# A change to a kernel

A Trainium2 kernel in raw Bass. Each change is traced through the code before it is run; then its result is given, and at the end why.

## The inputs

From the reference program:

~~~python
D_MODEL = 1024
BATCH = 1
SEQ = 512
DEPTH = 2
CHUNK = 64
N_META = 16
META_PAD = CHUNK - N_META
N_A_LAYERS = DEPTH // 2
N_B_LAYERS = DEPTH - N_A_LAYERS
ROPE_THETA = 10000.0
NORM_EPS = 1e-6
NEG_INF = -1e30
RET_HEADS = 4
RET_QK_DIM = D_MODEL // RET_HEADS
RET_V_DIM = 2 * RET_QK_DIM
RET_QK_WIDTH = RET_HEADS * RET_QK_DIM
RET_VAL_WIDTH = RET_HEADS * RET_V_DIM
RET_IN_WIDTH = 2 * RET_QK_WIDTH + 2 * RET_VAL_WIDTH
SWA_HEAD_DIM = 64
SWA_Q_HEADS = D_MODEL // SWA_HEAD_DIM
SWA_KV_HEADS = 4
SWA_GROUP = SWA_Q_HEADS // SWA_KV_HEADS
SWA_WINDOW = 128
WINDOW_CHUNKS = SWA_WINDOW // CHUNK
KV_WIDTH = SWA_KV_HEADS * SWA_HEAD_DIM
N_GROUPS = 4
EXPERTS_PER_GROUP = 4
N_EXPERTS = N_GROUPS * EXPERTS_PER_GROUP
EXPERT_FF = 256
TOP_K_INNER = 2
kernel_name = "yoco_retention_swa_sink_hier_moe"
_drawn_inputs = setup_inputs
def setup_inputs(seed: int = 0) -> dict:
    key = jax.random.key(seed)
    ks = jax.random.split(key, 24)
    f32 = jnp.float32
    def nrm(k, shape, fan_in):
        return jax.random.normal(k, shape, f32) * (fan_in ** -0.5)
    def gain(k, shape):
        return 1.0 + 0.02 * jax.random.normal(k, shape, f32)
    return {
        "x": jax.random.normal(ks[0], (BATCH, SEQ, D_MODEL), f32),
        "meta_tokens": jax.random.normal(ks[1], (N_META, D_MODEL), f32),
        "ret_norm": gain(ks[2], (N_A_LAYERS, D_MODEL)),
        "ret_w_in": nrm(ks[3], (N_A_LAYERS, D_MODEL, RET_IN_WIDTH), D_MODEL),
        "ret_w_out": nrm(ks[4], (N_A_LAYERS, RET_VAL_WIDTH, D_MODEL), RET_VAL_WIDTH),
        "kv_norm": gain(ks[5], (D_MODEL,)),
        "kv_w": nrm(ks[6], (D_MODEL, 2 * KV_WIDTH), D_MODEL),
        "kv_b": 0.02 * jax.random.normal(ks[7], (2 * KV_WIDTH,), f32),
        "swa_norm": gain(ks[8], (N_B_LAYERS, D_MODEL)),
        "swa_w_q": nrm(ks[9], (N_B_LAYERS, D_MODEL, SWA_Q_HEADS * SWA_HEAD_DIM), D_MODEL),
        "swa_b_q": 0.02 * jax.random.normal(ks[10], (N_B_LAYERS, SWA_Q_HEADS * SWA_HEAD_DIM), f32),
        "swa_sinks": 0.5 * jax.random.normal(ks[11], (N_B_LAYERS, SWA_Q_HEADS), f32),
        "swa_w_o": nrm(ks[12], (N_B_LAYERS, SWA_Q_HEADS * SWA_HEAD_DIM, D_MODEL), SWA_Q_HEADS * SWA_HEAD_DIM),
        "swa_b_o": 0.02 * jax.random.normal(ks[13], (N_B_LAYERS, D_MODEL), f32),
        "moe_norm": gain(ks[14], (DEPTH, D_MODEL)),
        "moe_w_group": nrm(ks[15], (DEPTH, D_MODEL, N_GROUPS), D_MODEL),
        "moe_w_router": nrm(ks[16], (DEPTH, D_MODEL, N_EXPERTS), D_MODEL),
        "moe_w_gate": nrm(ks[17], (DEPTH, N_EXPERTS, D_MODEL, EXPERT_FF), D_MODEL),
        "moe_w_up": nrm(ks[18], (DEPTH, N_EXPERTS, D_MODEL, EXPERT_FF), D_MODEL),
        "moe_w_down": nrm(ks[19], (DEPTH, N_EXPERTS, EXPERT_FF, D_MODEL), EXPERT_FF),
        "final_norm": gain(ks[20], (D_MODEL,)),
    }
def setup_inputs(seed=0):
    import zlib
    import numpy as np
    out = dict(_drawn_inputs(seed))
    spreads = {}
    factors = {'kv_norm': 6.954,
     'swa_norm': 7.414,
     'swa_b_q': 5.684,
     'swa_sinks': 8.0,
     'final_norm': 8.7,
     'kv_b': 3.83,
     'swa_b_o': 8.0}
    for name, (base, spread) in spreads.items():
        noise = np.random.default_rng([zlib.crc32(name.encode()), seed]).standard_normal(out[name].shape)
        drawn = base * np.exp(spread * noise) if base else spread * noise
        out[name] = __import__('jax').numpy.asarray(drawn.astype(out[name].dtype))
    for name, factor in factors.items():
        out[name] = (out[name] * factor).astype(out[name].dtype)
    return out
~~~

## The kernel

This version passes the check below. Parts that the changes do not touch are left out, as marked.

~~~python
import numpy as np
from contextlib import ExitStack
import concourse.bass as bass
from concourse import mybir
D = 1024
KT = D // 128
SEQ, N_META, CHUNK = 512, 16, 64
POS = N_META + SEQ
NT = SEQ // 128
META = NT
HALF = POS // 2
HEADS, QK, VD = 4, 256, 512
KV_HEADS, HD = 4, 64
# ... lines 14 to 17 left out
BLK = 128
# ... lines 19 to 71 left out
class Fills:
    def __init__(self, full, free):
        self.full, self.free = full, free
        self.total = [0] * 8
        self.at = {}
# ... lines 77 to 85 left out
    def bank(self, name):
        return self.at[name][0]
    def wait_free(self, eng, name, i=0):
        b, n, per = self.at[name]
        if n or not isinstance(i, int):
            eng.wait_ge(self.free[b], i * per + n)
    def wait_full(self, eng, name, i=0):
        b, n, per = self.at[name]
        eng.wait_ge(self.full[b], i * per + (n + 1))
    def wait_read(self, eng, name, i=0):
        b, n, per = self.at[name]
        eng.wait_ge(self.free[b], i * per + (n + 1))
class Steps:
    def __init__(self, eng, sem):
        self.eng, self.sem, self.n, self.i, self.per, self.off = eng, sem, 0, None, 0, 0
# ... lines 101 to 107 left out
    def done(self, ins):
        ins.then_inc(self.sem, 1)
# ... lines 110 to 113 left out
    def wait(self):
        self.eng.wait_ge(self.sem, self.count())
# ... lines 116 to 118 left out
def build(nc, a, out):
    F, I, R = mybir.dt.float32, mybir.dt.int32, mybir.dt.float32r
# ... lines 121 to 123 left out
    with ctx:
        def sem(name):
            return ctx.enter_context(nc.semaphore(name))
        def sb(name, shape, dt=F):
            return ctx.enter_context(nc.sbuf_tensor(name, shape, dt))
        def col0(t):
            return 0 if t == META else N_META + 128 * t
# ... lines 131 to 133 left out
        ident, ones, mean512, tri = (con[:, c:c + 128] for c in (C_ID, C_ONE, C_512, C_TRI))
# ... lines 135 to 141 left out
        ps = ctx.enter_context(nc.psum_tensor("ps", [128, 8, 512], F))
# ... lines 143 to 146 left out
        with ExitStack() as first:
            ring, xT, arena = (first.enter_context(nc.sbuf_tensor(n, shape, F)) for n, shape in shared)
# ... lines 149 to 167 left out
        cv = Carve()
        ret_xn = cv(5, D)
        cv.at = 0
# ... lines 171 to 178 left out
        assert VALUES - ROPE == (KT + 2) * POS
        v_tm = cv(5, VD)
        s_meta, s_t = cv(POS), cv(NT, 512)
        gate = cv(4, POS)
        o_fm, sq = cv(4, POS), cv(4, POS)
        o_pairs = s_t.rearrange("p a b -> p (a b)")[:, 0:2 * POS].rearrange("p (a b) -> p a b", a=2)
# ... lines 185 to 187 left out
        ret_junk = s_t.rearrange("p a b -> p (a b)")[:, 0:D]
# ... lines 189 to 195 left out
        cv = Carve()
        down = cv(RING, 2, D)
        xg = cv(RING, D)
        xgT = cv(RING, KT, 128)
        yo = cv(RING, D)
        moe_junk = [arena[:, VALUES + KT * 512:VALUES + KT * 512 + D], arena[:, cv.at:cv.at + D]]
        cv.at = 5 * D + KT * POS
        gat = cv(5, 2, D)
        next_junk = arena[:, cv.at:cv.at + D]
        th, hid1, hid = cv(RING, FF), cv(FF), cv(RING, FF)
        hidT = cv(2, 128)
        lg = cv(5, 20)
        small = cv(2200)
        xn = cv(5, D)
# ... lines 210 to 225 stand in the diff
        fo = cv(NT, D)
        fin_g = cv(D)
        slot_rows = nc.dram_tensor("slot_rows", (SLOTS, D), F).ap()
        slot_out = nc.dram_tensor("slot_out", (SLOTS, D), F).ap()
        full = [sem(f"bank_full{b}") for b in range(8)]
        free = [sem(f"bank_free{b}") for b in range(8)]
        fl = Fills(full, free)
        w_in = [sem(f"weights_in{s}") for s in range(RING)]
        x_in = [sem(f"x_in_{t}") for t in range(5)]
        piece_in = [[sem(f"w_piece_in{n}_{m}") for m in range(4)] for n in range(2)]
        hi_made, lo_made, x_hi_made, x_lo_made, y_hi_made, y_split = (sem(n) for n in (
            "w_hi_made", "w_lo_made", "x_hi_made", "x_lo_made", "y_hi_made", "y_split"))
        o_summed, sq_summed = sem("outputs_summed"), sem("squares_summed")
        s_const, s_zero, s_zeroed, s_rt, s_gains = (sem(n) for n in (
            "const_in", "zero_made", "slots_zeroed", "ret_tables_in", "gains_in"))
        TILES5 = [META, 0, 1, 2, 3]
        MOE_TILES = [[0, 1, 2, 3, META], [0, 1, 2, 3]]
        A, B, C, E = 0, 2, 4, 6
        def norm_plan(tag, tiles):
            fl.phase([(f"{tag}{t}", 2 * (n % 4)) for n, t in enumerate(tiles)])
        norm_plan("n0_", TILES5)
        def head_plan(z, rounds):
            names = ("Q1", "Q2", "K1", "K2", "MU", "V01", "V23", "V4", "SM", "S01", "S23", "VAR",
                     "G0", "G1", "G2", "G3", "O0", "O1", "O2", "O3")
            fl.phase([(x + z, (A, B, C, E)[n % 4]) for n, x in enumerate(names)
# ... lines 251 to 257 left out
        def moe_plan(l):
            norm_plan(f"m{l}_", MOE_TILES[l])
# ... lines 260 to 266 left out
        moe_plan(0)
        norm_plan("n1_", TILES5)
        t_norm1 = list(fl.total)
        fl.phase([(f"KV{t}", n) for n, t in enumerate(TILES5)])
        fl.phase([("Qa0", 6), ("Qb0", 7)])
        fl.phase([(f"KT{t}", (5, 0, 1, 2, 3)[n]) for n, t in enumerate(TILES5)])
        t_kv = list(fl.total)
        plan = [("QT0", 0)]
        for t in range(NT):
# ... lines 276 to 285 stand in the diff
        def all_read(eng, totals):
            for b in range(8):
                if totals[b]:
                    eng.wait_ge(free[b], totals[b])
        def pair(b):
            return ps[:, b:b + 2, 0:HALF]
        def halves(ap):
            return ap.rearrange("p (g c) -> p g c", g=2)
        def sigs(names, tag):
            return {n: sem(f"{n}{tag}") for n in names.split()}
        nrm = {k: sigs("sq_done var_done rstd_done xn_done", k) for k in ("_r", "_m0", "_s", "_m1", "_f")}
        q_ready, k_ready, gt_done, squared, y_ready, wo_used = (sem(n) for n in (
            "q_ready", "k_ready", "gate_tanh_done", "squared", "y_ready", "w_out_used"))
        mo = [sigs("eg_in eg_out d_in d_out mask_ready eb_ready slot_ready scattered "
                   "tanh_done y_out0 y_out1 y_out2 x_in0 x_in1 x_in2 down_in0 down_in1 down_in2 "
# ... lines 301 to 308 stand in the diff
        dsem_m = [sem(f"dve_steps_moe{l}") for l in range(2)]
        N_M = [0, NBLK[0] + 4]
        N_KV = NBLK[0]
        N_Q, N_O = N_KV + 1, N_KV + 3
        def w_at(n):
            return ring[:, n % RING].rearrange("p (k c) -> p k c", k=KT)
        def w_wait(eng, n, i=0):
            eng.wait_ge(w_in[n % RING], i * 16 + 16 * (n // RING + 1))
        QK_, V_C, G_ = 0, 1, 2
# ... lines 318 to 323 left out
        def piece_arrived(eng, z, i, c, m):
            if c == V_C:
                eng.wait_ge(piece_in[1][m], i * 16 + 32 if z == "r" else 16 * head_of(z, i) + 16)
            else:
                late = 16 if c == G_ else 0
                eng.wait_ge(piece_in[0][m], i * 32 + (48 + late) if z == "r" else 32 * head_of(z, i) + 16 + late)
        def out_piece_arrived(eng, n, m):
            eng.wait_ge(piece_in[1 - n % 2][m], 16 * ((HEADS if n % 2 == 0 else 2 * HEADS) + n // 2 + 1))
        def out_chunk_used(eng, n):
            if n % 2:
                fl.wait_full(eng, f"W{n // 2}_4")
            else:
                eng.wait_ge(wo_used, n // 2 + 1)
        def flat(ap):
            return ap.rearrange("p a b -> p (a b)")
        def view(at, *shape):
            v = small[:, at:at + int(np.prod(shape))]
# ... lines 341 to 343 left out
            return v.rearrange(f"p ({' '.join(names)}) -> p {' '.join(names)}", **dict(zip(names[1:], shape[1:])))
# ... lines 345 to 348 left out
        (_, OV, T1, TOP, EQ, OHG, EG, G44, SEL, M1, M2, OH1, OH2, DX, MA, MB, W1, W2, PRE, C5, NB, Z16, INCL, EB, EBS,
# ... lines 350 to 358 left out
        def block_full(eng, l, b, k, i=0):
            eng.wait_ge(full[b], block_count(l, b, k, i))
        def block_read(eng, l, b, k, i=0):
            eng.wait_ge(free[b], block_count(l, b, k, i))
        def stage(k, i, unit=16):
            return i * unit + unit * (k // RING + 1)
        def block_index(k, i):
            return slice(k, k + 1) if isinstance(i, int) else bass.ds(i * RING + k, 1)
        def outputs_read(eng, n):
            for m in range(4):
                b, at, _ = fl.at[f"O{m}a"]
                per = fl.at[f"O{m}r"][2]
# ... lines 371 to 376 stand in the diff
        def _(sp):
            def chunk(n, src):
                sp.dma_start(ring[:, n % RING], src).then_inc(w_in[n % RING], 16)
            for t in range(NT):
                sp.dma_start(h[:, t, :], a["x"][0, 128 * t:128 * t + 128, :]).then_inc(x_in[t], 16)
            def piece(slot, m, src):
                sp.dma_start(w_raw[slot][:, m].rearrange("p k c -> p (k c)"), src).then_inc(piece_in[slot][m], 16)
            for slot, c in ((0, QK_), (1, V_C)):
                for m in range(4):
                    piece(slot, m, a["w_ret"][0, c, m])
            def head(z, i):
                w = a["w_ret"][1:HEADS]
                for m, last in enumerate(("Q1", "Q2", "K1", "K2")):
# ... lines 390 to 396 left out
                for m in range(4):
                    fl.wait_full(sp, f"G{m}{z}", i)
# ... lines 399 to 408 left out
            def first_weights(l, readers):
# ... lines 410 to 412 left out
                for k in range(RING):
                    sp.dma_start(flat(down[:, k]), a["w_down"][l, k]).then_inc(mo[l][f"down_in{k}"], 16)
# ... lines 415 to 449 left out
            for dst, src in ((stab, a["t_swa"]), (sink_b, a["swa_sinks"][0].partition_broadcast(128)),
# ... lines 451 to 453 left out
                sp.dma_start(dst, src).then_inc(s_swat, 16)
# ... lines 455 to 458 left out
            sp.dma_start(flat(wo_b), a["w_o"][1]).then_inc(wo_b_in, 16)
            first_weights(1, ((0, lambda: fl.wait_full(sp, f"Qa{NT - 1}")), (1, lambda: fl.wait_full(sp, f"Qb{NT - 1}")),
                              (2, lambda: fl.wait_full(sp, f"WO{NT - 1}"))))
# ... lines 462 to 468 left out
            sp.wait_ge(s_out, 16 * NT)
        @block.tensor
        def _(pe):
            mm = nc.tensor.matmul
            def transposed(tag, tiles, src, sig):
                for n, t in enumerate(tiles):
# ... lines 475 to 480 left out
                    last.then_inc(full[b], 1)
# ... lines 482 to 489 left out
            def feature_major_product(name, i, m):
# ... lines 491 to 497 left out
                last.then_inc(full[b], 1)
            def columns(bank, r):
                return ps[0:r, bank, :].rearrange("p (m c) -> p m c", m=4)
            def head_mean(name, total, i):
# ... lines 502 to 505 left out
                last.then_inc(full[b], 1)
            def head(z, i):
# ... lines 508 to 514 left out
                for name, tiles in (("V01", (0, 1)), ("V23", (2, 3)), ("V4", (META,))):
# ... lines 516 to 522 left out
                    last.then_inc(full[b], 1)
                hd = head_of(z, i)
                pe.wait_ge(q_ready, hd * 2 + 2)
                pe.wait_ge(k_ready, hd * 2 + 2)
# ... lines 527 to 532 left out
                last.then_inc(full[b], 1)
                for name, tiles in (("S01", (0, 1)), ("S23", (2, 3))):
# ... lines 535 to 540 left out
                    last.then_inc(full[b], 1)
                if z != "a":
                    pe.wait_ge(sq_summed, hd)
# ... lines 544 to 549 left out
                for m in range(4):
# ... lines 551 to 561 left out
                    last.then_inc(full[b], 1)
# ... lines 563 to 568 left out
            for hf in range(2):
                groups = [(f"W{hf}_01", (0, 1)), (f"W{hf}_23", (2, 3)), (f"W{hf}_4", (META,))]
                for c in range(2):
# ... lines 572 to 574 left out
                    for name, tiles in groups:
# ... lines 576 to 578 left out
                        for g, t in enumerate(tiles):
                            at = slice(col0(t), col0(t) + rows(t))
# ... lines 581 to 585 left out
                        if c == 1:
                            last.then_inc(full[b], 1)
# ... lines 588 to 592 left out
            def experts(l):
                m, tiles = mo[l], MOE_TILES[l]
                transposed(f"m{l}_", tiles, xn, nrm[f"_m{l}"])
                for n, t in enumerate(tiles):
                    fl.wait_read(pe, f"m{l}_{t}")
# ... lines 598 to 602 left out
                last.then_inc(full[0], 1)
# ... lines 604 to 606 left out
                mm(ps[:, 2, 128:128 + n], ones, masks(l)[:, 0:n], start=True, stop=True).then_inc(full[2], 1)
                all_read(pe, t_blocks[l])
                def rows_to_features(k, i):
# ... lines 610 to 615 left out
                    last.then_inc(full[B_ROWS], 1)
                def gate_up(k, i):
# ... lines 618 to 625 left out
                    last.then_inc(full[b], 1)
                def hidden_to_features(k, i):
# ... lines 628 to 631 left out
                    last.then_inc(full[B_HID], 1)
                def down_project(k, i):
                    pe.wait_ge(m[f"down_in{k % RING}"], stage(k, i))
                    block_read(pe, l, B_HID, k, i)
                    for half, b in enumerate((B_YA, B_YB)):
# ... lines 637 to 641 left out
                        last.then_inc(full[b], 1)
# ... lines 643 to 666 left out
            for t in TILES5:
                b = fl.bank(f"KV{t}")
                fl.wait_free(pe, f"KV{t}")
                for k in range(KT):
                    last = mm(ps[0:rows(t), b, :], xTk[:, k, col0(t):col0(t) + rows(t)], w_at(N_KV)[:, k, :],
                              start=(k == 0), stop=(k == KT - 1))
                last.then_inc(full[b], 1)
            def project_q(t):
                for c, name in enumerate((f"Qa{t}", f"Qb{t}")):
                    b = fl.bank(name)
                    w_wait(pe, N_Q + c)
                    fl.wait_free(pe, name)
                    for k in range(KT):
                        last = mm(ps[:, b, :], xT[:, k, col0(t):col0(t) + 128], w_at(N_Q + c)[:, k, :],
                                  start=(k == 0), stop=(k == KT - 1))
                    last.then_inc(full[b], 1)
            project_q(0)
            for n, t in enumerate(TILES5):
                b, r = fl.bank(f"KT{t}"), rows(t)
                fl.wait_free(pe, f"KT{t}")
                pe.wait_ge(kr_ready, n + 1)
                for j in range(KV_HEADS):
                    last = nc.tensor.transpose(ps[:, b, 128 * j:128 * j + r], kr[0:r, n % 2, j, :], ident[0:r, 0:r])
                last.then_inc(full[b], 1)
            all_read(pe, t_kv)
            def transpose_q(t):
                fl.wait_free(pe, f"QT{t}")
                pe.wait_ge(q_rot, t + 1)
                for k in range(KT):
                    last = nc.tensor.transpose(ps[:, k // 4, 128 * (k % 4):128 * (k % 4) + 128],
                                               qr[:, 128 * k:128 * k + 128], ident)
                last.then_inc(full[0], 1)
# ... lines 699 to 756 stand in the diff
                    for k in range(KT):
                        last = mm(ps[:, 4 + c, :], oT1[:, k, :], w[:, k, :],
                                  start=(k == 0), stop=(k == KT - 1))
                last.then_inc(full[4], 1)
            all_read(pe, t_swa)
            experts(1)
        @block.scalar
        def _(act):
            def squares(tiles, sig, junk, ready):
                for n, t in enumerate(tiles):
# ... lines 767 to 772 left out
            act.dma_start(h[0:N_META, META, :], a["meta_tokens"]).then_inc(x_in[META], 16)
            act.dma_start(con[:, :], a["t_con"]).then_inc(s_const, 16)
            act.dma_start(flat(gains[:, :, :]), a["gains"]).then_inc(s_gains, 16)
            act.dma_start(wr[:, :, :, :].rearrange("p a b c -> p (a b c)"), a["w_route"]).then_inc(s_gains, 16)
            act.dma_start(arena[:, ROPE:ROPE + NRT], a["t_ret"]).then_inc(s_rt, 16)
            squares(TILES5, nrm["_r"], ret_junk, lambda t: act.wait_ge(x_in[t], 16))
            def hi_part(slot, to, m):
                nc.scalar.activation(w_hi[to][:, m], w_raw[slot][:, m], ACT.Copy).then_inc(hi_made, 1)
            for n, t in enumerate(TILES5):
                fl.wait_read(act, f"n0_{t}")
                c = slice(col0(t), col0(t) + rows(t))
                nc.scalar.activation(x_hi[:, :, c], xT[:, :, c], ACT.Copy).then_inc(x_hi_made, 1)
# ... lines 785 to 789 left out
            def square_outputs(z, i):
                fl.wait_read(act, "MU" + z, i)
                nc.scalar.activation(flat(sq), flat(o_fm), ACT.Square).then_inc(squared, 1)
            def deviation(z, i):
                b = fl.bank("VAR" + z)
                fl.wait_full(act, "VAR" + z, i)
                nc.scalar.activation(halves(rs), pair(b), ACT.Sqrt, bias=con[:, C_EPS:C_EPS + 1]).then_inc(free[b], 1)
            def head(z, i):
                def copy_outputs(m):
                    b = fl.bank(f"O{m}{z}")
                    fl.wait_full(act, f"O{m}{z}", i)
                    nc.scalar.activation(halves(o_fm[:, m, :]), pair(b), ACT.Copy).then_inc(free[b], 1)
                def clear_slots(j):
                    n = MAXBLK // (2 * HEADS)
                    dst = slot_rows.rearrange("(h j b p) c -> h j p b c", j=2, b=n, p=BLK)
                    dst = dst[1:][bass.ds(i, 1), j].rearrange("a p b c -> p (a b) c") if z == "r" else dst[head_of(z, i), j]
                    act.dma_start(dst, zero.unsqueeze(1).to_broadcast([128, n, D])).then_inc(s_zeroed, 16)
# ... lines 807 to 812 left out
                for name, t, n in (("V01", 0, 2), ("V23", 2, 2)):
                    b = fl.bank(name + z)
                    fl.wait_full(act, name + z, i)
                    nc.scalar.activation(v_tm[:, t:t + n, :], ps[:, b:b + 2, :], ACT.Copy).then_inc(free[b], 1)
# ... lines 817 to 819 left out
                nc.scalar.activation(v_tm[0:N_META, META, :], ps[0:N_META, b, :], ACT.Copy).then_inc(free[b], 1)
# ... lines 821 to 827 left out
                for m in range(4):
                    fl.wait_full(act, f"G{m}{z}", i)
# ... lines 830 to 859 left out
            def experts(l, ready):
# ... lines 861 to 873 left out
                def hidden_of(k, i):
                    block_full(act, l, B_HID, k, i)
                    nc.scalar.activation(flat(hidT), ps[:, B_HID, 0:FF], ACT.Copy).then_inc(free[B_HID], 1)
                def results_of(k, i):
# ... lines 878 to 880 left out
                    nc.scalar.activation(yo[:, j, 0:512], ps[:, B_YA, :], ACT.Copy).then_inc(free[B_YA], 1)
# ... lines 882 to 897 left out
                    block_step(k, 0)
                hidden_of(NBLK[l] - 1, 0)
                results_of(NBLK[l] - 1, 0)
            def after_retention(t):
                for hf in range(2):
                    fl.wait_read(act, f"W{hf}_4" if t == META else f"W{hf}_{'01' if t < 2 else '23'}")
            experts(0, after_retention)
            squares(TILES5, nrm["_s"], next_junk, lambda t: act.wait_ge(mo[0]["gath_used"], TILES5.index(t) + 1))
# ... lines 906 to 914 stand in the diff
            q_out(0)
            for t in range(NT):
                for g in range(2):
                    act.wait_ge(m_ready, 2 * t + g + 1)
                    for hd in range(8 * g, 8 * g + 8):
# ... lines 920 to 933 stand in the diff
        def _(dve):
            V_ = nc.vector
            def low_x(n, t):
                c = slice(col0(t), col0(t) + rows(t))
                dve.wait_ge(x_hi_made, n + 1)
                V_.tensor_tensor(x_lo[:, :, c], xT[:, :, c], x_hi[:, :, c], ALU.subtract).then_inc(x_lo_made, 1)
            def norm_tile(sig, n, t, dst):
                r = rows(t)
                dve.wait_ge(sig["rstd_done"], n + 1)
                V_.tensor_scalar(dst[0:r, t, :], h[0:r, t, :], rstd[0:r, t:t + 1], None, ALU.mult)\
                    .then_inc(sig["xn_done"], 1)
            def gained(dst, b, g, gain, c0, r):
                src = ps[:, b + g, :].rearrange("p (k c) -> p k c", k=4)[:, :, 0:r]
                return V_.tensor_tensor(dst[:, 4 * g:4 * g + 4, c0:c0 + r], src,
                                        gains[:, gain, 4 * g:4 * g + 4].unsqueeze(2).to_broadcast([128, 4, r]), ALU.mult)
            def feature_major(tag, t, gain):
                b = fl.bank(f"{tag}{t}")
                fl.wait_full(dve, f"{tag}{t}")
                gained(xT, b, 0, gain, col0(t), rows(t))
                gained(xT, b, 1, gain, col0(t), rows(t)).then_inc(free[b], 1)
            V_.memset(zero, 0.0).then_inc(s_zero, 1)
            for n, t in enumerate(TILES5):
# ... lines 956 to 968 left out
            def sum_outputs(hd, pairs):
                outputs_read(dve, hd)
                step(V_.tensor_tensor(pairs, o_fm[:, 0:2, :], o_fm[:, 2:4, :], ALU.add))
                V_.tensor_tensor(pairs[:, 0, :], pairs[:, 0, :], pairs[:, 1, :], ALU.add).then_inc(o_summed, 1)
            def sum_squares(z, i):
                dve.wait_ge(squared, i + 1 if z == "r" else {"s": HEADS - 1, "t": HEADS}[z])
                step(V_.tensor_tensor(sq[:, 0:2, :], sq[:, 0:2, :], sq[:, 2:4, :], ALU.add))
                V_.tensor_tensor(sq_sum, sq[:, 0, :], sq[:, 1, :], ALU.add).then_inc(sq_summed, 1)
            def center(z, i):
# ... lines 978 to 981 left out
                last.then_inc(free[b], 1)
            def gated(z, i):
# ... lines 984 to 989 left out
                dst = yT[:, bass.ds(i * 4, 4), :] if z == "r" else yT[:, 4 * before[z]:4 * before[z] + 4, :]
                V_.scalar_tensor_tensor(dst, o_fm, 0.5, gate, ALU.mult, ALU.mult).then_inc(y_ready, 1)
                dve.wait_ge(y_ready, i + 1 if z == "r" else before[z] + 1)
            def head(z, i):
                hd = head_of(z, i)
                if z != "a":
                    sum_outputs(i if z == "r" else HEADS - 2, o_pairs)
                for lo, hi, dst, sig in (("Q1", "Q2", qT, q_ready), ("K1", "K2", kT, k_ready)):
# ... lines 998 to 1002 left out
                    V_.tensor_tensor(halves(tmp[2]), pair(bh), halves(rope_c), ALU.mult).then_inc(free[bh], 1)
                    V_.tensor_tensor(halves(tmp[3]), pair(bl), halves(rope_s), ALU.mult).then_inc(free[bl], 1)
                    step.wait()
                    V_.tensor_tensor(dst[:, 0, :], tmp[0], tmp[1], ALU.subtract).then_inc(sig, 1)
                    fl.wait_read(dve, hi + z, i)
                    fl.wait_read(dve, lo + z, i)
                    V_.tensor_tensor(dst[:, 1, :], tmp[2], tmp[3], ALU.add).then_inc(sig, 1)
                    dve.wait_ge(sig, hd * 2 + 2)
# ... lines 1011 to 1016 left out
                V_.tensor_tensor(halves(s_meta[0:N_META, :]), pair(b)[0:N_META], halves(dec[0:N_META, :]),
                                 ALU.mult).then_inc(free[b], 1)
                for name, tiles in (("S01", (0, 1)), ("S23", (2, 3))):
# ... lines 1020 to 1024 left out
                    last.then_inc(free[b], 1)
                if z != "a":
                    gated(z, i)
                for m in range(4):
                    b = fl.bank(f"G{m}{z}")
                    dve.wait_ge(gt_done, hd * 4 + (m + 1))
                    V_.scalar_tensor_tensor(halves(gate[:, m, :]), halves(gate[:, m, :]), 1.0, pair(b),
                                            ALU.add, ALU.mult).then_inc(free[b], 1)
# ... lines 1033 to 1038 left out
            def split_y(hd):
# ... lines 1040 to 1042 left out
                dve.wait_ge(y_hi_made, hd + 1)
# ... lines 1044 to 1056 left out
            for hf in range(2):
                for name, t, n in ((f"W{hf}_01", 0, 2), (f"W{hf}_23", 2, 2)):
                    b = fl.bank(name)
                    fl.wait_full(dve, name)
                    hh = h[:, t:t + n, 512 * hf:512 * hf + 512]
                    V_.tensor_tensor(hh, ps[:, b:b + 2, :], hh, ALU.add).then_inc(free[b], 1)
# ... lines 1063 to 1067 left out
                hh = h[0:N_META, META, 512 * hf:512 * hf + 512]
                V_.tensor_tensor(hh, ps[0:N_META, b, :], hh, ALU.add).then_inc(free[b], 1)
            def experts(l):
# ... lines 1071 to 1082 left out
                V_.tensor_copy(flat(lg[:, 0:NT, :]), ps[:, 0, 0:20 * NT]).then_inc(free[0], 1)
# ... lines 1084 to 1143 left out
                V_.tensor_tensor(sl, ps[:, 2, 0:16 * nt].rearrange("p (t e) -> p t e", e=16), before[:, 0:nt, :],
                                 ALU.add).then_inc(free[2], 1)
# ... lines 1146 to 1161 left out
                def widen(k, i):
# ... lines 1163 to 1165 left out
                    last.then_inc(free[B_ROWS], 1)
                def hidden(k, i):
# ... lines 1168 to 1170 left out
                    V_.scalar_tensor_tensor(hid[:, j, :], hid1, 0.5, ps[:, b, FF:2 * FF], ALU.mult, ALU.mult)\
                        .then_inc(free[b], 1)
                def results_of(k, i):
# ... lines 1174 to 1176 left out
                    V_.tensor_copy(yo[:, j, 512:1024], ps[:, B_YB, :]).then_inc(free[B_YB], 1)
# ... lines 1178 to 1196 left out
                def combine(t):
# ... lines 1198 to 1201 left out
                    V_.scalar_tensor_tensor(h[0:r, t, :], gat[0:r, t, 1, :], v(W2, nt)[0:r, t:t + 1],
                                            h[0:r, t, :], ALU.mult, ALU.add).then_inc(m["gath_used"], 1)
# ... lines 1204 to 1206 left out
            def kv_features(t):
# ... lines 1208 to 1214 left out
                last.then_inc(free[b], 1)
# ... lines 1216 to 1233 left out
            def rotate_sum(A_, B_, outs):
                step.wait()
                for o in outs:
                    last = V_.tensor_tensor(o, A_.rearrange("p (h c) -> p h c", c=64),
                                            B_.rearrange("p (h c) -> p h c", c=64), ALU.add)
                return last
            for n, t in enumerate(TILES5):
                b, r = fl.bank(f"KV{t}"), rows(t)
# ... lines 1242 to 1244 left out
                V_.tensor_tensor(kvs[0:r, n % 2, :], ps[0:r, b, :], kvb[0:r, :], ALU.add).then_inc(free[b], 1)
# ... lines 1246 to 1250 left out
                rotate_parts(kvs[0:r, n % 2, 0:256], t, r, 4, flat(kA)[0:r], flat(kB)[0:r])
                rotate_sum(flat(kA)[0:r], flat(kB)[0:r],
                           [kr[0:r, n % 2, :, 0:64], kr[0:r, n % 2, :, 64:128]]).then_inc(kr_ready, 1)
            def biased_q(t):
                for c, name in enumerate((f"Qa{t}", f"Qb{t}")):
                    fl.wait_full(dve, name)
                    if c == 0 and t:
                        fl.wait_full(dve, f"QT{t - 1}")
                        dve.wait_ge(q_rot, t)
                    b = fl.bank(name)
                    V_.tensor_tensor(qs[:, 512 * c:512 * c + 512], ps[:, b, :], qb[:, 512 * c:512 * c + 512],
                                     ALU.add).then_inc(free[b], 1)
            def rotate_q(t):
                fl.wait_read(dve, f"Qa{t}")
                fl.wait_read(dve, f"Qb{t}")
                rotate_parts(qs, t, 128, 16, qA, qr)
            def rotated_q(t):
                rotate_sum(qA, qr, [qr.rearrange("p (h c) -> p h c", c=64)]).then_inc(q_rot, 1)
# ... lines 1269 to 1274 stand in the diff
                        b = fl.bank(f"S{t}_{p}")
                        fl.wait_full(dve, f"S{t}_{p}")
                        h0 = head_pair(p)[0]
                        V_.scalar_tensor_tensor(P[:, h0:h0 + 3:2, :], ps[:, b, :].rearrange("p (h k) -> p h k", h=2),
                                                HD ** -0.5, mask, ALU.mult, ALU.add).then_inc(free[b], 1)
                        fl.wait_read(dve, f"S{t}_{p}")
                        step.done(V_.tensor_reduce(mx[:, h0:h0 + 3:2], P[:, h0:h0 + 3:2, :], X, ALU.max))
# ... lines 1282 to 1308 stand in the diff
                fl.wait_full(dve, f"WO{t}")
                dve.wait_ge(bo_added, t + 1)
                V_.tensor_tensor(h[:, t, :], flat(ps[:, 4:6, :]), h[:, t, :], ALU.add).then_inc(free[4], 1)
            combine = experts(1)
            dve.wait_ge(fin_in, 16)
            for n in range(NT + 1):
                if n < NT:
                    combine(n)
                if n:
                    t = n - 1
                    dve.wait_ge(nrm["_f"]["rstd_done"], t + 1)
                    V_.scalar_tensor_tensor(fo[:, t, :], h[:, t, :], rstd[:, t:t + 1], fin_g, ALU.mult, ALU.mult)\
                        .then_inc(fin_done, 1)
        @block.gpsimd
        def _(pool):
            G = nc.gpsimd
            def deviations(tiles, sig):
                for n, t in enumerate(tiles):
                    r = rows(t)
                    pool.wait_ge(sig["sq_done"], n + 1)
                    G.tensor_scalar(var[0:r, t:t + 1], ss[0:r, t:t + 1], 1.0 / D, EPS, ALU.mult, ALU.add)\
                        .then_inc(sig["var_done"], 1)
                    pool.wait_ge(sig["var_done"], n + 1)
                    G.tensor_tensor(rstd[0:r, t:t + 1], var[0:r, t:t + 1], con[0:r, C_NH:C_NH + 1], ALU.pow)\
# ... lines 1333 to 1335 left out
            def low_piece(slot, to, m, number):
                pool.wait_ge(hi_made, number)
                G.tensor_tensor(w_lo[slot][:, m], w_raw[slot][:, m], w_hi[to][:, m], ALU.subtract).then_inc(lo_made, 1)
# ... lines 1339 to 1349 left out
            def experts(l):
# ... lines 1351 to 1355 left out
                for t in tiles:
                    r = rows(t)
                    for c in range(2):
                        G.indirect_dma_start(slot_rows, bass.IndirectOffsetOnAxis(slot_i[0:r, c, t:t + 1], 0),
# ... lines 1360 to 1362 left out
                for t in TILES5[l:]:
                    r = rows(t)
                    for c in range(2):
                        G.indirect_dma_start(gat[0:r, t, c, :], None, slot_out,
                                             bass.IndirectOffsetOnAxis(slot_i[0:r, c, t:t + 1], 0))\
                            .then_inc(m[f"gathered{t}"], 16)
            experts(0)
            deviations(TILES5, nrm["_s"])
            pool.wait_ge(s_swat, 80)
            for t in range(NT):
# ... lines 1373 to 1378 stand in the diff
                G.tensor_copy(V[0:r, t, :], kvs[0:r, n % 2, 256:512]).then_inc(V_ready, 1)
            pool.wait_ge(VX_zero, 1)
            pool.wait_ge(V_ready, 5)
            for t in range(NT):
                G.tensor_copy(VX[0:N_META, t, :], V[0:N_META, META, :]).then_inc(VX_ready, 1)
                if t:
                    G.tensor_copy(VX[64:128, t, :], V[64:128, t - 1, :]).then_inc(VX_ready, 1)
            experts(1)
            deviations(MOE_TILES[1], nrm["_f"])
_NAMES = ["x", "meta_tokens", "kv_b", "swa_b_q", "swa_sinks", "swa_b_o", "final_norm"]
def _chunks(w):
    kk, nn = w.shape[0] // D, w.shape[1] // 512
    w = w.reshape(kk, KT, 128, nn, 512).transpose(3, 0, 2, 1, 4)
    return np.ascontiguousarray(w.reshape(nn * kk, 128, KT * 512))
def _pieces(w):
    return np.ascontiguousarray(w.reshape(KT, 128, 4, 128).transpose(2, 1, 0, 3)).reshape(4, 128, KT * 128)
def _layout(i):
    out = {n: np.ascontiguousarray(i[n]) for n in _NAMES}
    w = i["ret_w_in"][0]
    heads = []
    for hd in range(HEADS):
        qk = np.concatenate([w[:, QK * hd:QK * hd + QK], w[:, D + QK * hd:D + QK * hd + QK]], axis=1)
        vg = [w[:, 2 * D + n * HEADS * VD + VD * hd:2 * D + n * HEADS * VD + VD * hd + VD] for n in range(2)]
        heads.append(np.stack([_pieces(x) for x in (qk, *vg)]))
    out["w_ret"] = np.stack(heads)
# ... lines 1404 to 1410 stand in the diff
    dn = i["moe_w_down"].reshape(2, EXPERTS, 2, 128, D).transpose(0, 1, 3, 2, 4)
    out["w_down"] = np.ascontiguousarray(dn).reshape(2, EXPERTS, 128, 2 * D)
    route = np.concatenate([i["moe_w_group"], i["moe_w_router"]], axis=2)
    out["w_route"] = np.ascontiguousarray(route.reshape(2, KT, 128, 20).transpose(2, 0, 1, 3)).reshape(128, -1)
    g = np.stack([i["ret_norm"][0], i["kv_norm"], i["swa_norm"][0], i["moe_norm"][0], i["moe_norm"][1]])
    out["gains"] = np.ascontiguousarray(g.reshape(5, KT, 128).transpose(2, 0, 1)).reshape(128, -1)
    return out
def kernel(**inputs):
# ... lines 1419 to 1425 left out
    out = nc.dram_tensor("out", (1, SEQ, D), mybir.dt.float32, kind="ExternalOutput").ap()
    build(nc, aps, out)
    return _run(nc, [{f"in_{n}": v for n, v in arrays.items()}], core_ids=[0]).results[0]["out"]
~~~

## The check

Each version is built for the chip and then run in the instruction-level simulator with its race detector on. The run must end, and the outputs must be finite and agree with the reference within bounds. A version can fail by a data race, a semaphore race, a deadlock, NaN or inf, wrong values, a read of memory that it has not written, or a refusal by the build. The simulator fills memory that was never written with NaN and refuses most reads of bytes that still belong to an earlier tile.

## Change 1, to the kernel above

~~~diff
--- before.py
+++ after.py
@@ -210,16 +210,16 @@
         cv = Carve()
         xn1 = cv(5, D)
         xTk = cv(KT, POS)
-        kT2 = cv(4, POS)
+        kX = cv(KV_HEADS, NT, 256)
+        PT = arena[:, cv.at:cv.at + 4 * 512].rearrange("p (n q) -> p n q", n=4)
         kr, kA, kB = cv(2, 4, 128), cv(4, 64), cv(4, 64)
         kvs = cv(2, 512)
         V, VX = cv(5, 256), cv(NT, 256)
-        qs, qA, qr, oN = cv(D), cv(D), cv(D), cv(D)
+        qs, qA, qr = cv(D), cv(D), cv(D)
         qT1, oT1 = cv(KT, 128), cv(KT, 128)
         stab = cv(NST)
         sink_b, mx, nmx, es, sx, sm, rc = (cv(16) for _ in range(7))
         kvb, qb, bo = cv(512), cv(D), cv(D)
-        PT = cv(2, 4, 128)
         P = arena[:, 0:16 * 256].rearrange("p (h k) -> p h k", h=16)
         wo_b = arena[:, 5 * D:5 * D + KT * 512].rearrange("p (k n) -> p k n", k=KT)
         cv = Carve()
@@ -276,10 +276,10 @@
             plan += [(f"S{t}_{p}", p % 6) for p in range(8)]
             if t + 1 < NT:
                 plan += [(f"Qa{t + 1}", 4), (f"Qb{t + 1}", 5)]
-            plan += [(f"AV{t}", 6)] + [(f"PT{t}_{p}", p % 4) for p in range(8)]
+            plan += [(f"AV{t}_0", 6), (f"AV{t}_1", 7)] + [(f"PT{t}_{n}", n % 4) for n in range(8)]
             if t + 1 < NT:
                 plan += [(f"QT{t + 1}", 0)]
-            plan += [(f"OT{t}", 2), (f"WO{t}", 4)]
+            plan += [(f"WO{t}", 4)]
         fl.phase(plan)
         t_swa = list(fl.total)
         moe_plan(1)
@@ -301,8 +301,8 @@
                    "gathered0 gathered1 gathered2 gathered3 gathered4 gath_used", f"_{l}") for l in range(2)]
         s_swat, kr_ready, V_ready, VX_zero, VX_ready = (sem(n) for n in (
             "swa_tables_in", "k_rotated", "V_ready", "VX_zeroed", "VX_ready"))
-        q_rot, m_ready, p_exp, snk_exp, bo_added = (sem(n) for n in (
-            "q_rotated", "max_ready", "p_exp", "sink_exp", "bo_added"))
+        q_rot, m_ready, p_exp, snk_exp, p_scaled, first_parts_used, k_padded, bo_added = (sem(n) for n in (
+            "q_rotated", "max_ready", "p_exp", "sink_exp", "p_scaled", "first_parts_used", "k_padded", "bo_added"))
         wo_b_in = sem("w_o_b_in")
         fin_done, s_out, fin_in = sem("final_done"), sem("out_stored"), sem("final_gain_in")
         dsem = {k: sem(f"dve_steps_{k}") for k in ("retention", "attention")}
@@ -371,6 +371,16 @@
                 eng.wait_ge(free[b], n * per + (at + 1))
         def head_pair(p):
             return (4 * (p // 2) + p % 2, 4 * (p // 2) + p % 2 + 2)
+        def part_buffer_free(eng, t, n):
+            earlier = (t, 0) if n >= 4 else (t - 1, 1)
+            if earlier[0] < 0:
+                return
+            if n % 4 < 2:
+                eng.wait_ge(first_parts_used, 2 * earlier[0] + earlier[1] + 1)
+            else:
+                fl.wait_full(eng, "AV%d_%d" % earlier)
+        def part_of(n):
+            return 2 * (n // 4) + n % 2, n % 4 // 2
         def masks(l):
             return view(0, EXPERTS * 5)
         @block.sync
@@ -699,58 +709,56 @@
             transpose_q(0)
             for t in range(NT):
                 fl.wait_read(pe, f"QT{t}")
-                ranges = ((0, 0, CHUNK), (CHUNK, col0(t) - CHUNK, CHUNK + 128)) if t else \
-                    ((0, 0, CHUNK), (CHUNK, 0, CHUNK), (2 * CHUNK, col0(t), 128))
-                for p in range(8):
-                    b = fl.bank(f"S{t}_{p}")
-                    fl.wait_free(pe, f"S{t}_{p}")
-                    for g, hd in enumerate(head_pair(p)):
-                        o = 64 * (hd % 2)
-                        q = qT1[o:o + 64, hd // 2, :]
-                        for at, c, n in ranges:
-                            last = mm(ps[:, b, 256 * g + at:256 * g + at + n], q,
-                                      kT2[o:o + 64, hd // 4, c:c + n], start=True, stop=True)
-                    last.then_inc(full[b], 1)
+                for j in range(KV_HEADS):
+                    for p in (2 * j, 2 * j + 1):
+                        fl.wait_free(pe, f"S{t}_{p}")
+                    for g in range(2):
+                        for p in (2 * j, 2 * j + 1):
+                            b, hd = fl.bank(f"S{t}_{p}"), head_pair(p)[g]
+                            o = 64 * (hd % 2)
+                            last = mm(ps[:, b, 256 * g:256 * g + 256], qT1[o:o + 64, hd // 2, :],
+                                      kX[o:o + 64, j, t, :], start=True, stop=True)
+                            if g == 1:
+                                last.then_inc(full[b], 1)
                 if t + 1 < NT:
                     project_q(t + 1)
-                fl.wait_free(pe, f"AV{t}")
-                def weigh(p):
-                    fl.wait_read(pe, f"PT{t}_{p}")
-                    for g in range(2):
-                        hd = 2 * p + g
-                        dst = ps[:, 6 + hd // 8, 64 * (hd % 8):64 * (hd % 8) + 64]
-                        j = 64 * (hd // 4)
-                        mm(dst, PT[:, p % 2, 2 * g, :], VX[:, t, j:j + 64], start=True, stop=False)
-                        last = mm(dst, PT[:, p % 2, 2 * g + 1, :], V[:, t, j:j + 64], start=False, stop=True)
-                    if p == 7:
-                        last.then_inc(full[6], 1)
+                def transpose_part(n):
+                    j, c = part_of(n)
+                    b = fl.bank(f"PT{t}_{n}")
+                    fl.wait_free(pe, f"PT{t}_{n}")
+                    pe.wait_ge(p_scaled, 4 * t + j + 1)
+                    for hh in range(4):
+                        last = nc.tensor.transpose(ps[:, b, 128 * hh:128 * hh + 128],
+                                                   P[:, 4 * j + hh, 128 * c:128 * c + 128], ident)
+                    last.then_inc(full[b], 1)
+                def weigh(pair_):
+                    b = fl.bank(f"AV{t}_{pair_}")
+                    fl.wait_free(pe, f"AV{t}_{pair_}")
+                    for c in range(2):
+                        for g in range(2):
+                            fl.wait_read(pe, f"PT{t}_{4 * pair_ + 2 * c + g}")
+                        for g in range(2):
+                            j = 2 * pair_ + g
+                            w = V if c else VX
+                            last = mm(ps[64 * g:64 * g + 64, b, :], w[:, t, 64 * j:64 * j + 64],
+                                      PT[:, 2 * c + g, :], start=(c == 0), stop=(c == 1))
+                        last.then_inc(full[b] if c else first_parts_used, 1)
                 if t == 0:
                     pe.wait_ge(V_ready, 5)
                     pe.wait_ge(VX_ready, 2 * NT - 1)
-                for p in range(8):
-                    b = fl.bank(f"PT{t}_{p}")
-                    fl.wait_free(pe, f"PT{t}_{p}")
-                    pe.wait_ge(p_exp, 16 * t + 2 * p + 2)
-                    for g in range(2):
-                        for c in range(2):
-                            last = nc.tensor.transpose(ps[:, b, 128 * (2 * g + c):128 * (2 * g + c) + 128],
-                                                       P[:, 2 * p + g, 128 * c:128 * c + 128], ident)
-                    last.then_inc(full[b], 1)
-                    if p:
-                        weigh(p - 1)
-                weigh(7)
+                for n in range(6):
+                    transpose_part(n)
+                weigh(0)
+                for n in range(6, 8):
+                    transpose_part(n)
+                weigh(1)
                 if t + 1 < NT:
                     transpose_q(t + 1)
-                fl.wait_free(pe, f"OT{t}")
-                fl.wait_read(pe, f"AV{t}")
-                for k in range(KT):
-                    last = nc.tensor.transpose(ps[:, 2 + k // 4, 128 * (k % 4):128 * (k % 4) + 128],
-                                               oN[:, 128 * k:128 * k + 128], ident)
-                last.then_inc(full[2], 1)
                 fl.wait_free(pe, f"WO{t}")
                 if t + 1 < NT:
                     fl.wait_read(pe, f"Qb{t + 1}")
-                fl.wait_read(pe, f"OT{t}")
+                for n in range(2):
+                    fl.wait_read(pe, f"AV{t}_{n}")
                 w_wait(pe, N_O)
                 pe.wait_ge(wo_b_in, 16)
                 for c, w in enumerate((w_at(N_O), wo_b)):
@@ -906,9 +914,16 @@
             for n, t in enumerate(TILES5):
                 b, r = fl.bank(f"KT{t}"), rows(t)
                 fl.wait_full(act, f"KT{t}")
-                nc.scalar.activation(kT2[:, :, col0(t):col0(t) + r],
-                                     ps[:, b, :].rearrange("p (j c) -> p j c", j=4)[:, :, 0:r], ACT.Copy)\
-                    .then_inc(free[b], 1)
+                src = ps[:, b, :].rearrange("p (j c) -> p j c", j=4)
+                if t == META:
+                    act.wait_ge(k_padded, 1)
+                    for tt in range(NT):
+                        last = nc.scalar.activation(kX[:, :, tt, 0:N_META], src[:, :, 0:r], ACT.Copy)
+                else:
+                    last = nc.scalar.activation(kX[:, :, t, 128:256], src, ACT.Copy)
+                    if t + 1 < NT:
+                        last = nc.scalar.activation(kX[:, :, t + 1, 64:128], src[:, :, 64:128], ACT.Copy)
+                last.then_inc(free[b], 1)
             def q_out(t):
                 fl.wait_full(act, f"QT{t}")
                 nc.scalar.activation(flat(qT1), flat(ps[:, 0:2, :]), ACT.Copy).then_inc(free[0], 1)
@@ -920,14 +935,19 @@
                         nc.scalar.activation(P[:, hd, :], P[:, hd, :], ACT.Exp, bias=nmx[:, hd:hd + 1],
                                              accum_out=sm[:, hd:hd + 1]).then_inc(p_exp, 1)
                     nc.scalar.activation(sx[:, 8 * g:8 * g + 8], es[:, 8 * g:8 * g + 8], ACT.Exp).then_inc(snk_exp, 1)
-                for p in range(1, 8, 2):
-                    b = fl.bank(f"PT{t}_{p}")
-                    fl.wait_full(act, f"PT{t}_{p}")
-                    nc.scalar.activation(flat(PT[:, 1]), ps[:, b, :], ACT.Copy).then_inc(free[b], 1)
+                for n in range(1, 8, 2):
+                    b = fl.bank(f"PT{t}_{n}")
+                    fl.wait_full(act, f"PT{t}_{n}")
+                    part_buffer_free(act, t, n)
+                    nc.scalar.activation(PT[:, n % 4, :], ps[:, b, :], ACT.Copy).then_inc(free[b], 1)
                 if t + 1 < NT:
                     q_out(t + 1)
-                fl.wait_full(act, f"OT{t}")
-                nc.scalar.activation(flat(oT1), flat(ps[:, 2:4, :]), ACT.Copy).then_inc(free[2], 1)
+                for n in range(2):
+                    b = fl.bank(f"AV{t}_{n}")
+                    fl.wait_full(act, f"AV{t}_{n}")
+                    if n == 0 and t:
+                        fl.wait_full(act, f"WO{t - 1}")
+                    nc.scalar.activation(flat(oT1[:, 4 * n:4 * n + 4, :]), ps[:, b, :], ACT.Copy).then_inc(free[b], 1)
             experts(1, lambda t: fl.wait_read(act, f"WO{t}"))
             squares(MOE_TILES[1], nrm["_f"], next_junk, lambda t: act.wait_ge(mo[1]["gath_used"], t + 1))
         @block.vector
@@ -1269,6 +1289,9 @@
             for part in (biased_q, rotate_q, rotated_q):
                 part(0)
             for t in range(NT):
+                if t:
+                    for n in range(8):
+                        fl.wait_full(dve, f"PT{t - 1}_{n}")
                 mask = stab[:, 480 + 256 * min(t, 1):480 + 256 * min(t, 1) + 256].unsqueeze(1).to_broadcast([128, 2, 256])
                 for g in range(2):
                     for p in range(4 * g, 4 * g + 4):
@@ -1282,27 +1305,29 @@
                     step.wait()
                     c = slice(8 * g, 8 * g + 8)
                     step(V_.tensor_tensor(mx[:, c], mx[:, c], sink_b[:, c], ALU.max))
-                    if t:
-                        dve.wait_ge(p_exp, 16 * t)
-                        dve.wait_ge(snk_exp, 2 * t)
                     step(V_.tensor_tensor(es[:, c], sink_b[:, c], mx[:, c], ALU.subtract))
                     V_.tensor_scalar(nmx[:, c], mx[:, c], -1.0, None, ALU.mult).then_inc(m_ready, 1)
-                for p, part in zip(range(0, 8, 2), (biased_q, rotate_q, rotated_q, None)):
-                    b = fl.bank(f"PT{t}_{p}")
-                    fl.wait_full(dve, f"PT{t}_{p}")
-                    V_.tensor_copy(flat(PT[:, 0]), ps[:, b, :]).then_inc(free[b], 1)
+                def scale_heads(g):
+                    dve.wait_ge(snk_exp, 2 * t + g + 1)
+                    dve.wait_ge(p_exp, 16 * t + 8 * g + 8)
+                    c = slice(8 * g, 8 * g + 8)
+                    step(V_.tensor_tensor(rc[:, c], sm[:, c], sx[:, c], ALU.add))
+                    step(V_.reciprocal(rc[:, c], rc[:, c]))
+                    for j in (2 * g, 2 * g + 1):
+                        hs = slice(4 * j, 4 * j + 4)
+                        V_.tensor_tensor(P[:, hs, :], P[:, hs, :], rc[:, hs].unsqueeze(2).to_broadcast([128, 4, 256]),
+                                         ALU.mult).then_inc(p_scaled, 1)
+                def copy_part(n):
+                    b = fl.bank(f"PT{t}_{n}")
+                    fl.wait_full(dve, f"PT{t}_{n}")
+                    part_buffer_free(dve, t, n)
+                    V_.tensor_copy(PT[:, n % 4, :], ps[:, b, :]).then_inc(free[b], 1)
+                scale_heads(0)
+                scale_heads(1)
+                for n, part in zip(range(0, 8, 2), (biased_q, rotate_q, rotated_q, None)):
+                    copy_part(n)
                     if t + 1 < NT and part:
                         part(t + 1)
-                dve.wait_ge(snk_exp, 2 * t + 2)
-                dve.wait_ge(p_exp, 16 * t + 16)
-                step(V_.tensor_tensor(rc, sm, sx, ALU.add))
-                step(V_.reciprocal(rc, rc))
-                fl.wait_full(dve, f"AV{t}")
-                if t:
-                    fl.wait_full(dve, f"OT{t - 1}")
-                V_.tensor_tensor(oN.rearrange("p (h c) -> p h c", c=64),
-                                 flat(ps[:, 6:8, :]).rearrange("p (h c) -> p h c", c=64),
-                                 rc.unsqueeze(2).to_broadcast([128, 16, 64]), ALU.mult).then_inc(free[6], 1)
                 if t == NT - 1:
                     for n in range(t):
                         norm_tile(nrm["_m1"], n, n, xn)
@@ -1373,6 +1398,7 @@
                 pool.wait_ge(nrm["_s"]["xn_done"], t + 2)
                 G.tensor_tensor(h[:, t, :], h[:, t, :], bo, ALU.add).then_inc(bo_added, 1)
             G.memset(flat(VX), 0.0).then_inc(VX_zero, 1)
+            G.memset(kX[:, :, :, 0:128], 0.0).then_inc(k_padded, 1)
             for n, t in enumerate(TILES5):
                 r = rows(t)
                 fl.wait_read(pool, f"KV{t}")
@@ -1404,7 +1430,8 @@
     w = i["ret_w_out"][0]
     out["w_ret_out"] = np.stack([_pieces(w[D * c:D * c + D, 512 * hf:512 * hf + 512])
                                  for hf in range(2) for c in range(2)])
-    out["w_kv"], out["w_q"], out["w_o"] = _chunks(i["kv_w"]), _chunks(i["swa_w_q"][0]), _chunks(i["swa_w_o"][0])
+    w_o = i["swa_w_o"][0].reshape(2, 2, 4, HD, D).transpose(0, 2, 1, 3, 4).reshape(D, D)
+    out["w_kv"], out["w_q"], out["w_o"] = _chunks(i["kv_w"]), _chunks(i["swa_w_q"][0]), _chunks(w_o)
     gu = np.concatenate([i["moe_w_gate"], i["moe_w_up"]], axis=3)
     out["w_gu"] = np.ascontiguousarray(gu.reshape(2, EXPERTS, KT, 128, 512).transpose(0, 1, 3, 2, 4)).reshape(
         2, EXPERTS, 128, KT * 512)
~~~

### Trace

1. The diff in order.
 - Arena: `kT2` becomes `kX` (4, NT, 256), `PT` becomes four 512-wide slots laid over the next carves, and `oN` goes.
 - Plan: `AV{t}_0` bank 6, `AV{t}_1` bank 7, eight `PT` fills on banks 0-3, `OT` removed.
 - Semaphores: `p_scaled`, `first_parts_used`, `k_padded`. Helpers: `part_buffer_free`, `part_of`.
 - PE: scores read `kX` in 256 columns, transposes go by part, and `weigh` makes feature-major outputs.
 - ACT: fills `kX`, copies odd parts, copies AV to `oT1`.
 - DVE: scales `P` before the transposes, copies even parts, loses the `oN` write and some waits.
 - Pool: memset of `kX`. Host: `w_o` rows permuted.

2. Addresses, in columns. `xn1` is 0-5120 and `xTk` 5120-9344. `kX` takes 4096: 9344-13440. `PT` is 13440-15488. `kr` is 13440-14464, `kA`/`kB` run to 14976, `kvs` to 16000, `V` to 17280, `VX` to 18304, `qs,qA,qr` to 21376, `qT1,oT1` to 23424, then `stab`. Growth is 4096-2112-1024-1024 = -64, so space is no concern.

3. `PT` lies on `kr`, `kA`, `kB` and `kvs` slot 0. Can the first copy at t=0 overwrite a pending read? The copy waits full of `PT0_n`. PE precedes those transposes with `pe.wait_ge(V_ready, 5)`, which covers Pool's reads of `kvs`. PE's own `KT` transposes of `kr` come earlier, and the Trainium skill's TensorE page says matmuls complete in program order. DVE's use of `kA`/`kB` precedes `kr_ready`, which PE awaited. The overlay is ordered.

4. Pool's memset of `kX` lands on MoE 0's `gat` (9344-19584). Pool has just awaited `xn_done` up to 5. That needs `rstd_done` 5, `sq_done` 5 and, through the `squares` ready function, `gath_used` 5. So the gathers have landed and `combine` has read them. A memset on Pool in SBUF is legal.

5. Is every `kX` byte written before its read? Memset covers columns 0:128 of all four tiles; META comes first in `TILES5`, and ACT waits `k_padded` 1 there. META writes 0:16 for tt=0..3. Tile 0 writes 128:256 of itself and 64:128 of tile 1; tile 3 writes only itself. `free[b]` is on the last copy of each fill and `all_read(pe, t_kv)` precedes scoring. Tile 0's 64:128 stay zero. The old ranges gave meta columns, preceding 64 keys, current 128; the new layout keeps those places. Columns 16:64 now score 0 before the additive mask instead of some other key; `VX` is zero there, and the mask already had to exclude those keys from the denominator.

6. Scores: j=0 gives p=0 heads (0,2) on rows 0-63 to bank 0, p=1 heads (1,3) on rows 64-127 to bank 1. Different row tiles go to different banks, so the PSUM page's row-tile hazard is avoided. j=3 uses p=6,7 on banks 0,1 after their `wait_free`. Bank 5 of `WO{t-1}` is counted on bank 4; the j=2 trip awaits `S{t}_4` as well as `S{t}_5` before writing. This closes.

7. Parts: n=0..3 map to (j,c) = (0,0),(1,0),(0,1),(1,1), slot n%4 = 2c+g; `weigh(0)` reads `PT[:, 2*c+g]` after `PT{t}_{2c+g}` is read. n=4..7 give j=2,3. `p_scaled` rises 4 per t in order j=0,1,2,3, matching `4*t+j+1`. Each `weigh` adds one to `first_parts_used`. For n=4, t=0 the wait is 1 (after `weigh(0)`, c=0); n=6 waits AV0_0; at t=1, n=0 waits 2 and n=2 waits AV0_1. At t=3, n=4 waits 7. The counts fit.

8. Could this cycle? PE issues parts 0-5 before `weigh(0)`; of the copies, part 4 needs only bank 0's copy of part 0, part 5 only ACT's copy of part 1. Copies 4 and 5 wait on `weigh(0)`, which needs copies 0-3. DVE places `biased_q(t+1)` after copy 0, and `project_q(t+1)` is already issued. `rotated_q` after copy 4 feeds `transpose_q`, which comes after `weigh(1)`. ACT's `q_out(t+1)` precedes its AV copies, yet no part of `transpose_q` needs those. No cycle appears.

9. AV: stationary K=128, M=64, moving N=512, output at partition 0 or 64, one bank. The two g groups both start with `start=True` in bank 6; does one clear the other's bits? They cover quadrants 0-1 and 2-3, which the PSUM page treats as independent. QT{t+1} on banks 0 and 1 follows `weigh(1)`, which awaited all PT reads, so bank 1 is covered too.

10. Removed waits. `p_exp` 16t and `snk_exp` 2t guarded `nmx` and `es`; `scale_heads(1)` of t-1 waits exactly those values. `P` is rewritten only after full of all eight `PT{t-1}_n`. `oT1` is rewritten after `WO{t-1}` full, and PE waits both AV reads before WO. For t=3, bank 5 was last read as S3_5, before `p_scaled`.

11. Later users of moved addresses. `moe_junk[1]` starts at 15360 and now hits `PT` slot 3, `kvs` slot 1 and `V`. ACT reaches that square only after awaiting AV3_1 full, when PE's reads are over. `xn` starts at 23932 and now covers the masks, `nmx`, `sm` and `rc`; the t=3 `norm_tile` follows `scale_heads(1)`, which awaited all of ACT's exponentials, and the copies, whose PT fulls need `p_scaled` complete. `bo` is read by Pool before `V_ready`. `next_junk` (19584-20608) now overlaps `qA`/`qr`; `sq_done` reaches DVE through `rstd_done` first. The table DMAs moved by 960; their guarding lines are left out. Both old and new spans mix `small` and `xn`, and nothing printed shows a gap.

12. Values: `oT1` chunk 4·pair+hh, partition 64g+d holds head 4(2·pair+g)+hh. The permutation `transpose(0, 2, 1, 3, 4)` of (pair,g,hh,d) gives rows (pair,hh,g,d), which match. Scaling `P` by 1/(sm+sx) before the product equals the old division afterwards.

13. Nothing found fails. The riskiest access is `PT` over `kr` and `kvs`, closed by `pe.wait_ge(V_ready, 5)` ahead of the first part transposes. The remaining doubt is the hidden guard of the table loads. The forecast is a pass.

Verdict before the run: it passes the check (chance of passing: 85 in 100).

### Result

The version passed the check. It also gave the right result on a Trainium2 chip.

## Why change 1 passed

A near version deadlocked:

~~~text
DeadlockException: Deadlock detected!
simulate(): machine quiescent with 57 timeline(s) still parked — deadlock:
  core 0 I-4409: parked on SemWait { wait: SyncWait { sync_type: semaphore, id: 114, ant_name: Some("bank_free6"), wait_mode: sem_ge_imm, wait_value: Some(53), wait_reg: None }, receive_overhead_ns: 29 }
  core 0 I-514: parked on SemWait { wait: SyncWait { sync_type: semaphore, id: 202, ant_name: Some("scattered_1"), wait_mode: sem_ge_imm, wait_value: Some(128), wait_reg: None }, receive_overhead_ns: 0 }
[cut]
~~~

From that version to this one:

~~~diff
--- before.py
+++ after.py
@@ -302,6 +302,6 @@
         s_swat, kr_ready, V_ready, VX_zero, VX_ready = (sem(n) for n in (
             "swa_tables_in", "k_rotated", "V_ready", "VX_zeroed", "VX_ready"))
-        q_rot, m_ready, p_exp, snk_exp, p_scaled, av_used, k_padded, bo_added = (sem(n) for n in (
-            "q_rotated", "max_ready", "p_exp", "sink_exp", "p_scaled", "weighed_parts", "k_padded", "bo_added"))
+        q_rot, m_ready, p_exp, snk_exp, p_scaled, first_parts_used, k_padded, bo_added = (sem(n) for n in (
+            "q_rotated", "max_ready", "p_exp", "sink_exp", "p_scaled", "first_parts_used", "k_padded", "bo_added"))
         wo_b_in = sem("w_o_b_in")
         fin_done, s_out, fin_in = sem("final_done"), sem("out_stored"), sem("final_gain_in")
@@ -373,6 +373,11 @@
             return (4 * (p // 2) + p % 2, 4 * (p // 2) + p % 2 + 2)
         def part_buffer_free(eng, t, n):
-            if t or n >= 4:
-                eng.wait_ge(av_used, 4 * t + n // 2 - 1)
+            earlier = (t, 0) if n >= 4 else (t - 1, 1)
+            if earlier[0] < 0:
+                return
+            if n % 4 < 2:
+                eng.wait_ge(first_parts_used, 2 * earlier[0] + earlier[1] + 1)
+            else:
+                fl.wait_full(eng, "AV%d_%d" % earlier)
         def part_of(n):
             return 2 * (n // 4) + n % 2, n % 4 // 2
@@ -738,5 +743,5 @@
                             last = mm(ps[64 * g:64 * g + 64, b, :], w[:, t, 64 * j:64 * j + 64],
                                       PT[:, 2 * c + g, :], start=(c == 0), stop=(c == 1))
-                        last.then_inc(av_used, 1)
+                        last.then_inc(full[b] if c else first_parts_used, 1)
                 if t == 0:
                     pe.wait_ge(V_ready, 5)
@@ -940,5 +945,5 @@
                 for n in range(2):
                     b = fl.bank(f"AV{t}_{n}")
-                    act.wait_ge(av_used, 4 * t + 2 * n + 2)
+                    fl.wait_full(act, f"AV{t}_{n}")
                     if n == 0 and t:
                         fl.wait_full(act, f"WO{t - 1}")
~~~

The place that could most easily break is the bookkeeping of banks 6 and 7. The plan registers `(f"AV{t}_0", 6), (f"AV{t}_1", 7)`, so `Fills` counts one full and one free increment for each of the four trips, and every later threshold on those banks includes them. In this version `last.then_inc(full[b] if c else first_parts_used, 1)` gives the full increment on the second part. ACT's `.then_inc(free[b], 1)` gives the free one.

The near version sent both parts to `av_used`. Its attention waits used that semaphore consistently, and ACT still raised `free`, so the attention loop itself had no missing signal. `full[6]` and `full[7]`, however, stayed four short. `norm_plan` then puts tile 3 of MoE 1 on bank 6. DVE's `fl.wait_full` there would stay four short, so DVE would never raise `free[6]`. The message shows a wait for `bank_free6` at 53, likely PE's `fl.wait_read` on `m1_3`; it does not name the pair. The wait for `scattered_1` at 128, four tiles by two scatters by 16, is likely downstream of it.

The rule comes from the code: each planned fill must raise `full` and `free` of its bank exactly once.

The trace in hindsight. The forecast was right. The layout numbers of steps 2, 4 and 11 recount correctly, as do the thresholds of step 7: 2, 7 and `AV0_1`. Steps 7 to 10 carried the verdict. Step 7 relied on `AV` full waits for slot reuse, and step 11 relied on `AV3_1` full for the junk square. None of them checked that each planned `AV` fill raises `full[b]` once, so that MoE 1 still finds its counts, although the printed `weigh` line does it. Step 5's statement about the mask rested on its unseen contents, and step 11 left the guard of the table loads to left-out lines. The pass in the simulator and the right result on the chip leave no failure from either in those runs.

To carry over. When a change renames or splits fills in a plan that counts per-bank signals, check that every planned fill raises `full` and `free` once, and follow the totals to the next phase that uses the bank, not only to the waits nearby.
